# A change to a kernel

A Trainium2 kernel in Tile. Each change is traced through the code before it is run; then its result is given, and at the end why.

## The inputs

From the reference program:

~~~python
D_MODEL = 1024
BATCH = 1
SEQ = 256
DEPTH = 1
DN_HEADS = 4
DN_HEAD_DIM = 128
DN_WIDTH = DN_HEADS * DN_HEAD_DIM
DN_CONV = 4
DN_CHUNK = 64
MB_HEADS = 8
MB_HEAD_DIM = 64
MB_WIDTH = MB_HEADS * MB_HEAD_DIM
MB_BLOCK = 256
MB_TOPK = 3
MB_QCHUNK = 32
N_BRANCH = 2
IN_COLS = 4 * DN_WIDTH + 2 * DN_HEADS + 4 * MB_WIDTH + N_BRANCH * D_MODEL
NORM_EPS = 1e-6
kernel_name = 'hybrid_deltanet_moba_gated_block'
_drawn_inputs = setup_inputs
def setup_inputs(seed: int = 0) -> dict:
    key = jax.random.key(seed)
    ks = jax.random.split(key, 16)
    nrm = jax.random.normal
    d = D_MODEL
    dt = jnp.exp(jax.random.uniform(ks[9], (DEPTH, DN_HEADS), minval=np.log(1e-3), maxval=np.log(1e-1)))
    return {
        'x': nrm(ks[0], (BATCH, SEQ, d), jnp.float32),
        'c': nrm(ks[1], (BATCH, d), jnp.float32),
        'w_ada': nrm(ks[2], (DEPTH, d, 3 * d), jnp.float32) * (0.5 * d ** -0.5),
        'b_ada': nrm(ks[3], (DEPTH, 3 * d), jnp.float32) * 0.1,
        'g_pre': 1.0 + 0.02 * nrm(ks[4], (DEPTH, d), jnp.float32),
        'g_post': 1.0 + 0.02 * nrm(ks[5], (DEPTH, d), jnp.float32),
        'w_in': nrm(ks[6], (DEPTH, d, IN_COLS), jnp.float32) * d ** -0.5,
        'conv_w': nrm(ks[7], (DEPTH, DN_CONV, 3 * DN_WIDTH), jnp.float32) * DN_CONV ** -0.5,
        'a_log': jnp.log(jax.random.uniform(ks[8], (DEPTH, DN_HEADS), minval=1.0, maxval=16.0)),
        'dt_bias': dt + jnp.log(-jnp.expm1(-dt)),
        'dn_norm_g': 1.0 + 0.02 * nrm(ks[10], (DEPTH, DN_HEAD_DIM), jnp.float32),
        'w_proj_dn': nrm(ks[11], (DEPTH, DN_WIDTH, d), jnp.float32) * DN_WIDTH ** -0.5,
        'w_proj_mb': nrm(ks[12], (DEPTH, MB_WIDTH, d), jnp.float32) * MB_WIDTH ** -0.5,
        'w_out': nrm(ks[13], (DEPTH, d, d), jnp.float32) * d ** -0.5,
    }
def setup_inputs(seed=0):
    import zlib
    import numpy as np
    out = dict(_drawn_inputs(seed))
    spreads = {}
    factors = {'g_pre': 5.577, 'g_post': 60.422, 'dn_norm_g': 27.069}
    for name, (base, spread) in spreads.items():
        noise = np.random.default_rng([zlib.crc32(name.encode()), seed]).standard_normal(out[name].shape)
        drawn = base * np.exp(spread * noise) if base else spread * noise
        out[name] = jnp.asarray(drawn.astype(out[name].dtype))
    for name, factor in factors.items():
        out[name] = (out[name] * factor).astype(out[name].dtype)
    return out
~~~

## The kernel

This version passes the check below. Parts that the changes do not touch are left out, as marked.

~~~python
from contextlib import ExitStack
import numpy as np
import concourse.bass as bass
import concourse.tile as tile
from concourse import mybir
from concourse._compat import with_exitstack
F32 = mybir.dt.float32
F32R = mybir.dt.float32r
AF = mybir.ActivationFunctionType
ALU = mybir.AluOpType
AX = mybir.AxisListType
PSUM = bass.MemoryType.PSUM
DRAM = bass.MemoryType.DRAM
P = 128
D = 1024
S = 256
KT = D // P
NT = S // P
H = 4
MH = 8
MD = 64
EPS = 1e-6
BA0 = 2048
MQ0, MK0, MV0, MZ0 = 2056, 2568, 3080, 3592
MG0 = 4104
SCALE = MD ** -0.5
PSI_C, PSI_B1, PSI_B2, PSI_GP, PSI_CW, PSI_GD, PSI_AL, PSI_DT, PSI_N = 0, 8, 16, 24, 32, 80, 81, 89, 97
C_U, C_M, C_BD, C_L16, C_AM, C_E, C_EO, C_N = 0, 128, 256, 320, 384, 768, 784, 786
BIG = 1e30
VW = 264
WARM1, WARM2, ACTSQ = 5, 0, 0
class Machine:
    PARTS = ("PE", "ACT", "DVE", "POOL", "SP")
    HOP = 210.0
    TABLES = {AF.Silu: 1, AF.Sqrt: 2, AF.Exp: 3, AF.Tanh: 3}
    TABLE_LOAD = 1300.0
    WINDOW = 3413.0
    PATIENCE = 300.0
    MARGIN = 2000.0
    ENTER, BETWEEN, LEAVE = 95.0, 220.0, (0.0, 0.0, 330.0, 255.0, 230.0, 212.0)
    BOOST = dict(ada=507800, ada0=-84600, ada1=-229100, ada2=-176400, ada3=33700, ada4=17000, ada5=-100, ada6=4400, ada7=19000, att=-18800, att0=1700, att1=1900, att2=438100, att3=484600, att4=70600, att5=113200, att6=-12600, att7=73000, beta=1810900, conv=-368600, conv0=283600, conv1=27700, conv2=-1253500, conv3=-399400, conv4=90600, conv5=-25500, cut=-36900, cut0=-61200, cut2=1703200, cut3=-600, cut4=-51600, cut5=16900, cut6=242800, cut7=78700, decay=717100, decay0=-621600, decay1=18200, fin0=-5800, fin1=-27400, first=987500, first0=-26800, first1=4700, first2=158400, first4=-188300, first5=45900, first6=46700, first7=-442300, gemm=-3700, gemm0=478300, gemm1=20100, gemm10=-26600, gemm11=-22600, gemm12=7400, gemm13=-14000, gemm14=-113500, gemm15=48600, gemm2=3336700, gemm3=1370100, gemm4=420300, gemm5=1447200, gemm6=-155800, gemm7=-42200, gemm8=1239600, gemm9=752300, gram=-20100, gram0=353000, gram1=-4500, mod=2552200, mod0=-72000, mod1=-104400, mod2=-51400, mod3=16100, mod4=-18000, mod5=-131300, mod6=-13600, mod7=90200, norm=256900, norm0=431600, norm1=681900, norm2=-1900, norm3=105600, norm4=26300, norm5=108700, out0=-203100, out0_0=-1033500, out0_3=900, out0_4=-400, out0_5=-1659900, out1=-179100, out1_0=-213400, out1_2=23500, out1_3=123700, out1_4=-28500, out1_5=-3807900, out1_6=-131200, out1_7=-26100, prep=-50500, proj=-1564100, proj0=631700, proj1=328300, proj2=57700, proj3=59300, proj4=-1000, proj5=-48200, proj6=-94200, proj7=-273900, quad=101700, rec=747000, start=-60100, subst=900, tail=-2029500, x=-20700)
    def __init__(self, nc):
        self.engines = dict(zip(self.PARTS, (nc.tensor, nc.scalar, nc.vector, nc.gpsimd, nc.sync)))
        self.ops = []
        self.past = {}
        self.stage("start")
    def stage(self, name, unit=""):
        self.name = name, unit
        self.boost = self.BOOST.get(name, 0.0) + self.BOOST.get(f"{name}{unit}", 0.0) * (unit != "")
    def engine(self, part):
        return _Engine(self, part)
    @staticmethod
    def region(ap):
        dims = list(ap.ap)
        if ap.space == DRAM:
            return ap.name, 0, 1, 1
        row, parts = dims[0]
        mask = 1
        for stride, size in reversed(dims[1:]):
            if stride:
                m = mask
                for i in range(1, size):
                    mask |= m << (i * stride)
        return ap.name, ap.offset // row, ap.offset // row + parts, mask << (ap.offset % row)
    def depend(self, op, ap, write, whole_bank):
        name, p0, p1, mask = self.region(ap)
        if name.startswith(("in_", "out_")):
            return
        bank = ap.space == PSUM
        if whole_bank:
            p0, p1, mask = 0, P, (1 << 512) - 1
        kept = []
        for o, q0, q1, m, w in self.past.get(name, ()):
            hit = q0 < p1 and p0 < q1 and m & mask
            cross = bank and (op["part"] == "PE") != (o["part"] == "PE")
            if o is not op and (w or write) and (hit or cross):
                op["deps"][o["n"]] = (o, "data" if w and hit else op["deps"].get(o["n"], (0, "anti"))[1])
            if not (write and p0 <= q0 and q1 <= p1 and not m & ~mask):
                kept.append((o, q0, q1, m, w))
        kept.append((op, p0, p1, mask, write))
        self.past[name] = kept
    def record(self, part, method, args, kw):
        op = dict(n=len(self.ops), part=part, method=method, args=args, kw=kw, deps={}, boost=self.boost, stage=self.name[0], unit=f"{self.name[0]}{self.name[1]}")
        out = kw.get("out", args[0] if args else None)
        outs = [a for a in (out, kw.get("accum_out")) if a is not None]
        ins = [a for a in list(args) + list(kw.values()) if isinstance(a, bass.AP) and not any(a is o for o in outs)]
        for a in ins:
            self.depend(op, a, False, False)
        for a in outs:
            self.depend(op, a, True, part == "PE" and kw.get("start", False))
        op["table"] = next((self.TABLES[a] for a in args if part == "ACT" and type(a) is AF and a in self.TABLES), 0)
        op["cost"], op["late"] = self.price(part, method, out, ins, args, kw)
        small = part == "PE" and method != "transpose" and min(list(ins[0].ap)[0][1], list(out.ap)[0][1]) <= 64
        op["mode"] = self.kind(ins[0], out) if small and method != "transpose" else 0
        op["heat"] = 0.25 if small and op["cost"] <= 80 else 0.5 if small else 1.0
        op["banks"] = sorted({a.name for a in [*outs, *ins] if part != "PE" and a.space == PSUM})
        self.ops.append(op)
        return op
    @staticmethod
    def kind(l, out):
        k, m = list(l.ap)[0][1], list(out.ap)[0][1]
        return 3 if k > 64 else 2 if m > 64 else 5 if k <= 32 else 4
    def turn(self, a, b):
        return 0.0 if a == b else self.ENTER if a == 0 else self.BETWEEN if b else self.LEAVE[a]
    @staticmethod
    def behind(op, others):
        for o in others:
            op["deps"].setdefault(o["n"], (o, "order"))
    @staticmethod
    def price(part, method, out, ins, args, kw):
        def free(ap):
            n = 1
            for _, size in list(ap.ap)[1:]:
                n *= size
            return n
        n = free(out)
        psum = any(a.space == PSUM for a in [out, *ins])
        if method == "dma_start":
            held = n * 4 * list(out.ap)[0][1] / 400.0
            return (50.0, 1900.0 + held) if part == "ACT" else (max(held, 450.0), 1900.0)
        if part == "PE":
            if method == "transpose":
# ... lines 123 to 126 left out
            if min(k, m) > 64:
                return max(n * 4 / 2.4 + 4, 140.0), 60.0
            return (32.0 if min(k, m) <= 32 else 1.8 * n if k == m else n * 2 / 2.4 + 2), 60.0
        if part == "ACT":
            held = sum(isinstance(kw.get(a), bass.AP) for a in ("bias", "scale", "accum_out"))
            return n * 0.833 + (50 if psum else 94) + 93 * held, 0.0
        if part == "DVE":
# ... lines 134 to 137 left out
            if method == "tensor_tensor_reduce":
                return (n + 66) / 0.96 + 60 * sum(isinstance(kw[a], bass.AP) for a in ("scale", "scalar")), 127.0
            if method == "scalar_tensor_tensor":
                return (n + 66) / 0.96 + 60 * isinstance(args[2], bass.AP), 127.0
            single = method == "tensor_copy" or method.startswith("tensor_scalar")
            held = 60 * (method == "tensor_scalar_mul" and isinstance(args[2], bass.AP))
            return ((n / 2 if single and not psum else n) + 66) / 0.96 + held, 127.0
        return n * 1.8 + 60, 60.0
    def wait(self, o, u, kind):
        if kind == "order":
            return 0.0
        if o["part"] == u["part"] and o["method"] != "dma_start":
            return 0.0 if kind == "anti" or o["part"] == "PE" else 130.0 if o["part"] == "ACT" else o["late"]
        return self.HOP + (o["late"] if kind == "data" or o["part"] == "PE" or o["method"] == "dma_start" else 0.0)
    def schedule(self):
        ops = self.ops
        users = [[] for _ in ops]
        for op in ops:
            for d, kind in op["deps"].values():
                users[d["n"]].append((op, kind))
        for op in reversed(ops):
            op["rank"] = op["cost"] + max((u["rank"] + self.wait(op, u, kind) for u, kind in users[op["n"]]), default=0.0)
        free = dict.fromkeys(self.PARTS, 600.0)
        table = 0
        window, busy, slow, mode, heavy = 0, 0.0, 2, 0, False
        left = [len(op["deps"]) for op in ops]
        ready = {p: [] for p in self.PARTS}
        used = {}
        def since(o):
            return max([o["from"], *(used[b][0] for b in o["banks"] if b in used and used[b][1] != o["part"])])
        for op in ops:
            op["from"] = 0.0
            if not left[op["n"]]:
                ready[op["part"]].append(op)
        for _ in ops:
            best = None
            for p in self.PARTS:
                if ready[p]:
                    t = max(free[p], min(since(o) for o in ready[p]))
                    if best is None or t < best[0]:
                        best = (t, p)
# ... lines 179 to 181 left out
            if p == "PE":
                share = busy / max(t - window * self.WINDOW, 1000.0)
                heavy = share < (0.75 if heavy else 0.6)
                if heavy:
                    able = [o for o in able if o["heat"] == 1 and since(o) <= t] or able
            o = max((o for o in able if since(o) <= t), key=key)
            soon = max((o for o in able if since(o) <= t + self.PATIENCE), key=key)
            if since(soon) + self.PATIENCE < t + o["cost"] and key(soon)[0] > key(o)[0] + self.MARGIN:
                o, t = soon, since(soon)
            ready[p].remove(o)
            if o["table"] and o["table"] != table:
                t = max(t, free[p] + self.TABLE_LOAD)
                table = o["table"]
            held = o["cost"]
            if p == "PE":
                while t >= (window + 1) * self.WINDOW:
# ... lines 198 to 207 left out
            for u, kind in users[o["n"]]:
                u["from"] = max(u["from"], t + held + self.wait(o, u, kind))
                left[u["n"]] -= 1
                if not left[u["n"]]:
                    ready[u["part"]].append(u)
        return sorted(ops, key=lambda o: (o["t"], o["n"]))
    def issue(self):
        for o in self.schedule():
            o["ins"] = getattr(self.engines[o["part"]], o["method"])(*o["args"], **o["kw"])
class _Engine:
    def __init__(self, machine, part):
        self.machine, self.part = machine, part
    def __getattr__(self, method):
        return lambda *args, **kw: self.machine.record(self.part, method, args, kw)
@with_exitstack
def block_kernel(ctx: ExitStack, tc: tile.TileContext, I, out):
    nc = tc.nc
    M = Machine(nc)
    T, A, V, G, DQ = (M.engine(p) for p in Machine.PARTS)
    add, sub, mul = ALU.add, ALU.subtract, ALU.mult
    pool = ctx.enter_context(tc.tile_pool(name="sb", bufs=1))
    ps = ctx.enter_context(tc.tile_pool(name="ps", bufs=1, space=PSUM))
# ... lines 230 to 234 left out
    def mem(shape, name, dtype=F32, tag=None):
        n = 1
        for d in shape[1:]:
            n *= d
        tag = tag or name
        if tag not in places:
            places[tag] = [pool.tile([P, sizes.get(tag, n)], dtype, name=f"{tag}_{i}") for i in range(counts.get(tag, 1))]
            turn[tag] = 0
        t = places[tag][turn[tag] % len(places[tag])]
        turn[tag] += 1
        v = t[: shape[0], :n]
        if len(shape) > 2:
            names = "abcd"[: len(shape) - 1]
            v = v.rearrange(f"p ({' '.join(names)}) -> p {' '.join(names)}", **dict(zip(names[1:], shape[2:])))
        return v
    banks = {tag: [ps.tile([P, 512], F32, name=f"bank_{tag}{i}") for i in range(n)] for tag, n in (("g", 2), ("d", 3), ("m", 3))}
    def bank(tag, name):
        n = turn[tag] = turn.get(tag, -1) + 1
        return banks[tag][n % len(banks[tag])]
    def mm(o, l, r, first, last=True):
        return T.matmul(o, l, r, start=first, stop=last, skip_group_check=True)
    def woven(ap):
        return ap.rearrange("p (q b a) -> p q a b", b=16, a=2)
    def lies(ap):
        return ap.rearrange("p (q a b) -> p q a b", b=16, a=2)
    def mmw(o, l, r, first, last=True):
        q = dict(a=2, b=16)
        return mm(o.rearrange("p (q b a) -> p q b a", **q), l, r.rearrange("p (q a b) -> p q b a", **q), first, last)
    def tok(t):
        return slice(t * P, (t + 1) * P)
    def v4(ap):
        return ap.rearrange("p (h c) -> p h c", h=H)
    def v2(ap):
        return ap.rearrange("p (i c) -> p i c", i=2)
    loads = []
    def load(dst, src):
        op = DQ.dma_start(dst, src)
        M.behind(op, loads[-1:])
        loads.append(op)
    def raw(name, i, cuts=1):
        src = I[name][i]
        t = mem([P, D], f"r_{name}{i}", tag="raw")
        n = D // cuts
        for c in range(cuts):
            load(t[:, c * n : (c + 1) * n], src[:, c * n : (c + 1) * n])
        return t
    def split(t, name, cuts=1, width=D):
        hi = mem([P, width], f"h_{name}", F32R, tag="whi")
        lo = mem([P, width], f"l_{name}", F32R, tag="wlo")
        n = width // cuts
        for c in range(cuts):
            cs = slice(c * n, (c + 1) * n)
            A.copy(hi[:, cs], t[:, cs])
            V.tensor_sub(lo[:, cs], t[:, cs], hi[:, cs])
        return hi, lo
    pr = mem([P, PSI_N + P], "pr")
    load(pr, I["small"])
    ident = pr[:, PSI_N : PSI_N + P]
# ... lines 293 to 297 left out
    def pieces_of(n):
        return (slice(0, 512), slice(512, D)) if n == 2 * KT - 1 else (slice(0, D),)
    def cuts(k, i):
        return 2 if k == KT - 1 or k == i == 0 else 1
    def load_k(k):
        for n in (2 * k, 2 * k + 1):
            wss[n] = mem([P, D], f"wss{n}", tag="wss")
            for c in pieces_of(n):
                load(wss[n][:, c], I["wss"][n][:, c])
        w1[k] = [raw("w1", 2 * k + i, cuts(k, i)) for i in range(2)]
# ... lines 308 to 313 left out
    first = A.activation(sc, pr[:, PSI_C : PSI_C + 8], AF.Silu)
# ... lines 315 to 356 left out
    V.tensor_mul(b2g, b2g, pr[:, PSI_GP : PSI_GP + 8])
    def ada(k):
        gp, b1 = pr[:, PSI_GP + k : PSI_GP + k + 1], pr[:, PSI_B1 + k : PSI_B1 + k + 1]
        for part in range(2):
            w, to = wss[2 * k + part], ab[:, k, part : part + 1]
            so_far = b2g[:, k : k + 1] if part else b1
            for c in pieces_of(2 * k + part):
                V.tensor_tensor_reduce(
                    out=w[:, c], in0=w[:, c], in1=scb[:, c], scale=gp if part else 1.0, scalar=so_far,
                    op0=mul, op1=add, accum_out=to,
                )
                so_far = to
    def h_ops(k):
        hf = mem([P, S], f"hf{k}", tag="cv")
        for h in (hhi[k], hf):
            A.activation(lies(h), lies(xT[:, k]) if k else woven(xb[0][:, 0:S]), AF.Identity, bias=ab[:, k, 0:1], scale=ab[:, k, 1:2])
        V.tensor_sub(hlo[k], hf, hhi[k])
    def phase1(k, parts):
        for j in range(16):
            whi, wlo = parts[j // 8]
            c = tok(j % 8)
            a = acc1[j // 2][:, (j % 2) * S : (j % 2 + 1) * S]
            mmw(a, whi[:, c], hhi[k], k == 0 and j % 2 == 0, False)
            mmw(a, whi[:, c], hlo[k], False, False)
            mmw(a, wlo[:, c], hhi[k], False, k == KT - 1)
    for k in range(KT):
        if k > 0:
            load_k(k)
        M.stage("ada", k)
        ada(k)
        M.stage("mod", k)
        h_ops(k)
        M.stage("cut", k)
        parts = [split(w1[k][i], f"w{k}{i}", cuts(k, i)) for i in range(2)]
        M.stage("first", k)
        phase1(k, parts)
    M.stage("rest")
    cst = mem([P, C_N], "cst")
    load(cst, I["cst"])
    U = cst[:, C_U : C_U + P]
    MNEG = cst[:, C_M : C_M + P]
    BD = cst[:, C_BD : C_BD + 64]
    L16 = cst[:, C_L16 : C_L16 + 64]
    AM = cst[:, C_AM : C_AM + 384]
    E16 = cst[:, C_E : C_E + 16]
    EO = cst[:, C_EO : C_EO + 2]
    kq = mem([P, H, 2, S], "kq", tag="xT")
    vT = mem([P, H, S], "vT", tag="vT")
    mqT = mem([P, 4, S], "mqT", tag="mq")
    mkT = mem([P, 4, S], "mkT", tag="mk")
    mv = mem([P, NT, 512], "mv", tag="mv")
    szd = mem([P, NT, H * P], "szd")
    szm = mem([P, H, S], "szm")
    gts = [mem([P, 2, 2, S], f"gts{i}", tag="wss") for i in range(4)]
    silus, exps = [], []
    def ev_copy(dst):
        return lambda b: A.copy(dst, v2(b))
    def ev_tanh(dst):
        return lambda b: exps.append(A.activation(dst, v2(b), AF.Tanh, scale=0.5))
    def ev_silu(dst):
        return lambda b: silus.append(A.activation(dst, b.rearrange("p (i t c) -> p i t c", i=2, t=NT), AF.Silu))
    zd, zm = szd.rearrange("p t (h c) -> p h t c", h=H), szm.rearrange("p h (t c) -> p h t c", t=NT)
    jobs = [ev_silu(zd[:, 0:2]), ev_silu(zd[:, 2:4]), ev_silu(zm[:, 0:2]), ev_silu(zm[:, 2:4])]
    jobs += [ev_copy(mkT[:, 0:2]), ev_copy(mkT[:, 2:4]), ev_copy(mv[:, :, 0:256]), ev_copy(mv[:, :, 256:512])]
    jobs += [ev_tanh(gts[m // 2][:, m % 2]) for m in range(8)]
    gate = []
    order = []
    def gate_part(k):
        t = raw("wg", k)
        if k == 0:
            gate.append(mem([P, D], "acg", tag="vT"))
            V.tensor_scalar_mul(gate[0], t, sc[:, 0:1])
        else:
            V.scalar_tensor_tensor(gate[0], t, sc[:, k : k + 1], gate[0], op0=mul, op1=add)
    lg = mem([P, 2, NT, H], "lg")
    lgw = mem([P, 2, NT, H], "lgw")
    def gemm_v():
        bs = [bank(tag, f"v{t}") for t, tag in enumerate("gm")]
        for k0, k1 in ((0, 3), (3, 6), (6, 8)):
            n = (k1 - k0) * VW
# ... lines 437 to 439 left out
            for t in range(NT):
                for k in range(k0, k1):
                    o, c = bs[t][:, 0:VW], slice((k - k0) * VW, (k - k0 + 1) * VW)
                    turns = [(hhi, whi), (hlo, whi), (hhi, wlo)]
                    for n, (l, r) in enumerate(turns):
                        rv = r[:, c].rearrange("p (a b) -> p b a", a=2)
                        last = mm(o.rearrange("p (b a) -> p b a", a=2), l[k][:, tok(t)], rv, k == n == 0, k == KT - 1 and n == 2)
                        op = op if n else last
                    M.behind(op, order[-1:])
                    order.append(last)
        for t in range(NT):
            A.copy(lgw[:, :, t], bs[t][:, 256:VW].rearrange("p (n h) -> p n h", n=2))
            A.copy(mv[:, t, 0:256], bs[t][:, 0:256])
    def gemm(i):
        b = bank("g", f"g{i}")
        for j in range(2):
            whi, wlo = split(raw("w2", 2 * i + j - 2 * (i > 6)), f"w2{i}{j}")
            for k in range(KT):
                if i == 7:
                    kk, t = 4 * j + k // 2, k % 2
                    c = slice((k // 2) * 256, (k // 2 + 1) * 256)
                    o, h, l = b[:, t * 256 : (t + 1) * 256], hhi[kk][:, tok(t)], hlo[kk][:, tok(t)]
                    op = mmw(o, h, whi[:, c], kk == 0 and t == 0, False)
                    mmw(o, l, whi[:, c], False, False)
                    last = mmw(o, h, wlo[:, c], False, kk == KT - 1)
                else:
                    o = b[:, j * S : (j + 1) * S]
                    op = mmw(o, whi[:, tok(k)], hhi[k], j == 0 and k == 0, False)
                    mmw(o, whi[:, tok(k)], hlo[k], False, False)
                    last = mmw(o, wlo[:, tok(k)], hhi[k], False, k == KT - 1)
                M.behind(op, order[-1:])
                order.append(last)
        jobs[i](b)
    M.stage("conv")
    for i in range(2):
        A.copy(mqT[:, 2 * i : 2 * i + 2], v2(acc1[i]))
    cvs = {}
    def conv_src(j):
        return acc1[2 + j // 2][:, (j % 2) * S : (j % 2 + 1) * S]
    def conv_tap(j, i):
        return pr[:, PSI_CW + j * 4 + i : PSI_CW + j * 4 + i + 1]
    def conv0(n):
        for j in (2 * n, 2 * n + 1):
            cvs[j] = mem([P, S], f"cv{j}", tag="cv")
            A.activation(cvs[j], conv_src(j), AF.Copy, scale=conv_tap(j, 3))
    def conv1(n):
        for i in (2, 1, 0):
            d = 3 - i
            for j in (2 * n, 2 * n + 1):
                V.scalar_tensor_tensor(cvs[j][:, d:S], conv_src(j)[:, 0 : S - d], conv_tap(j, i), cvs[j][:, d:S], op0=mul, op1=add)
    def conv2(n):
        for j in (2 * n, 2 * n + 1):
            dst = kq[:, j, 0] if j < 4 else (kq[:, j - 4, 1] if j < 8 else vT[:, j - 8])
            silus.append(A.activation(dst, cvs[j], AF.Silu))
    for n in range(6):
        M.stage("conv", n)
        conv0(n)
        conv1(n)
        conv2(n)
    M.stage("gemm")
    for i in (0, 6, *range(1, 6), *range(7, 16)):
        M.stage("gemm", i)
        gemm_v() if i == 6 else gemm(i)
    M.stage("prep")
    V.stream_shuffle(lg.rearrange("p n t h -> p (n t h)"), lgw.rearrange("p n t h -> p (n t h)"), [16 * (i % 2) + i // 2 for i in range(32)])
    sm = mem([P, 13, 8], "sm")
    beta, z, w, q8, g8, gc, eng, sk, rk, b2, kd, rq, _ = (sm[:, i] for i in range(13))
    lga, lgb = lg[:, 1].rearrange("p t h -> p (t h)"), lg[:, 0].rearrange("p t h -> p (t h)")
    V.tensor_add(lga, lga, pr[:, PSI_DT : PSI_DT + 8])
    lgf = lg.rearrange("p n t h -> p (n t h)")
    ex = mem([P, 32], "ex")
    V.scalar_tensor_tensor(ex[:, 0:16], lgf, -1.0, lgf, op0=mul, op1=ALU.min)
    V.tensor_scalar_min(ex[:, 16:24], lgb, 0.0)
    V.tensor_copy(ex[:, 24:32], pr[:, PSI_AL : PSI_AL + 8])
    M.stage("norm")
    ss = mem([P, 2, 8], "ss")
    ktok = mem([P, H, P], "ktok")
    for n in range(2):
        for t in range(NT):
            M.stage("norm", 2 * n + t)
            pt = bank("d", f"kt{n}{t}")
            for h in range(H):
                T.transpose(pt[:, tok(h)], kq[:, h, n, tok(t)], ident)
            if n == 0 and t == 0:
                V.tensor_copy(ktok, v4(pt))
            for h in range(H):
                A.activation(pt[:, tok(h)], pt[:, tok(h)], AF.Square, accum_out=ss[:, n, 4 * t + h : 4 * t + h + 1])
    M.stage("norm")
    V.tensor_scalar_add(ss, ss, EPS)
    root = A.activation(ss, ss, AF.Sqrt)
    M.behind(root, silus)
    M.behind(A.activation(ex, ex, AF.Exp), [root])
    V.tensor_copy(sk, ss[:, 0])
    V.reciprocal(ss, ss)
    V.tensor_copy(rk, ss[:, 0])
    V.tensor_scalar_mul(rq, ss[:, 1], P ** -0.5)
    r8 = mem([P, 8, P], "r8", tag="r8")
    for t in range(NT):
        M.stage("norm", 4 + t)
        pt = bank("d", f"vt{t}")
        for h in range(H):
            T.transpose(pt[:, tok(h)], vT[:, h, tok(t)], ident)
        V.tensor_tensor(r8[:, 4 * t : 4 * t + 4], v4(pt), sk[:, 4 * t : 4 * t + 4].unsqueeze(2).to_broadcast([P, H, P]), mul)
    M.stage("att")
    obh = mem([P, 2, H, S], "obh", F32R)
    obl = mem([P, 2, H, S], "obl", F32R)
    halves = (slice(0, 64), slice(64, 128))
    rs = mem([P, MH, 2], "rs")
    mx = mem([P, MH, 2], "mx")
    cut = ((0, slice(0, 128)), (1, slice(128, 384)))
    pex = {}
    def scores(pair):
        M.stage("att", pair)
        banks_ = {h: bank("m", f"s{h}") for h in (2 * pair, 2 * pair + 1)}
        turns = []
        for q, k in ((slice(0, P), slice(0, P)), (slice(P, S), slice(0, S))):
            for h, s_ in banks_.items():
                pp = halves[h % 2]
                op = mm(s_[:, 0:128] if q.start == 0 else s_[:, 128:384], mqT[pp, pair, q], mkT[pp, pair, k], q.start == 0)
                op["cost"] = 107.0 if q.start == 0 else 213.0
                M.behind(op, turns[-1:])
                turns.append(op)
        for h, s_ in banks_.items():
            sms = mem([P, 384], f"sms{h}", tag="sms")
            for t, c in cut:
                V.tensor_tensor_reduce(out=sms[:, c], in0=s_[:, c], in1=AM[:, c], scale=1.0, scalar=-3e38, op0=add, op1=ALU.max, accum_out=mx[:, h, t : t + 1])
            V.tensor_scalar_mul(mx[:, h], mx[:, h], -SCALE)
            e = mem([P, 384], f"pex{h}", tag="pex")
            for t, c in cut:
                ex_ = A.activation(lies(e[:, c]), woven(sms[:, c]), AF.Exp, bias=mx[:, h, t : t + 1], scale=SCALE, accum_out=rs[:, h, t : t + 1])
                M.behind(ex_, [root])
                exps.append(ex_)
            V.reciprocal(rs[:, h], rs[:, h])
            for t, c in cut:
                A.activation(e[:, c], e[:, c], AF.Copy, scale=rs[:, h, t : t + 1])
            pex[h] = e
    def values(pair):
        M.stage("att", 4 + pair)
        pts, turns = [], []
        pair_ = [bank("m", f"pt{h}") for h in (2 * pair, 2 * pair + 1)]
        for h, pt in zip((2 * pair, 2 * pair + 1), pair_):
            for i in range(3):
                op = T.transpose(pt[:, tok(i)], pex[h][:, tok(i)], ident)
                M.behind(op, turns[-1:])
                turns.append(op)
        for h, pt in zip((2 * pair, 2 * pair + 1), pair_):
            pT = mem([P, 384], f"pT{h}", tag="sms")
            A.copy(pT, pt[:, 0:384])
            pts.append(pT)
        o = bank("m", f"po_m{pair}")
        for i in range(2):
            vc = slice((2 * pair + i) * MD, (2 * pair + i + 1) * MD)
            mm(o[halves[i], 0:S], mv[:, 0, vc], pts[i][:, 0:S], True, False)
        for i in range(2):
            vc = slice((2 * pair + i) * MD, (2 * pair + i + 1) * MD)
            mm(o[halves[i], P:S], mv[:, 1, vc], pts[i][:, S : S + P], False, True)
        obm = mem([P, S], f"obm{pair}", tag="obm")
        V.tensor_mul(obm, o[:, 0:S], szm[:, pair])
        A.copy(lies(obh[:, 1, pair]), woven(obm))
        V.tensor_sub(lies(obl[:, 1, pair]), woven(obm), lies(obh[:, 1, pair]))
    scores(0)
    for pair in range(4):
        if pair < 3:
            scores(pair + 1)
        values(pair)
    M.stage("beta")
    V.tensor_scalar_add(beta, ex[:, 0:8], 1.0)
    e8 = ex[:, 8:16]
    V.tensor_scalar_add(z, e8, 2.0)
    V.reciprocal(beta, beta)
    V.reciprocal(z, z)
    V.tensor_mul(beta, beta, ex[:, 16:24])
    V.tensor_mul(z, z, e8)
    V.tensor_mul(b2, rk, rk)
    V.tensor_mul(w, z, z)
    V.tensor_mul(b2, b2, beta)
    V.tensor_scalar_mul(q8, w, 1.0 / 15)
    for n in (13, 11, 9, 7, 5, 3):
        V.scalar_tensor_tensor(q8, q8, 1.0 / n, w, op0=add, op1=mul)
    V.scalar_tensor_tensor(q8, q8, 1.0, z, op0=add, op1=mul)
    V.tensor_scalar_max(z, lga, 0.0)
    V.scalar_tensor_tensor(q8, q8, 2.0, z, op0=mul, op1=add)
    V.scalar_tensor_tensor(g8, q8, -1.0, ex[:, 24:32], op0=mul, op1=mul)
    pg = bank("d", "pg")
    mm(pg[:, 0:8], U, g8, True)
    mm(pg[:, 8:12], ones, g8[:, 0:4], False)
    V.tensor_copy(gc, pg[:, 0:8])
    V.tensor_sub(kd[:, 0:4], pg[:, 8:12], gc[:, 0:4])
    A.activation(kd[:, 0:4], kd[:, 0:4], AF.Exp)
    A.activation(eng[:, 4:8], gc[:, 4:8], AF.Exp)
    V.tensor_mul(kd[:, 0:4], kd[:, 0:4], b2[:, 0:4])
    V.tensor_scalar_mul(eng[:, 4:8], eng[:, 4:8], -1.0)
    M.stage("decay")
    gr = mem([P, 8], "gr", F32R)
    gs = mem([P, 2, 8], "gs")
    V.tensor_copy(gr, g8)
    V.tensor_copy(gs[:, 0], gr)
    V.tensor_sub(gs[:, 1], g8, gs[:, 0])
    DT = mem([P, 8, P], "DT", tag="DT")
    qg = mem([P, H, P], "qg")
    for t in range(NT):
        M.stage("decay", t)
        gb = bank("d", f"gb{t}")
        ug = (obl, obh)[t][:, 0].rearrange("p h (n i) -> p n h i", n=2)
        for n in range(2):
            V.tensor_tensor(
                ug[:, n], U.unsqueeze(1).to_broadcast([P, H, P]),
                gs[:, n, 4 * t : 4 * t + 4].unsqueeze(2).to_broadcast([P, H, P]), mul,
            )
            mm(v4(gb), onesr, ug[:, n], n == 0, n == 1)
        for h in range(H):
            th = 4 * t + h
            V.scalar_tensor_tensor(DT[:, th], gb[:, tok(h)], gc[:, th : th + 1], MNEG, op0=sub, op1=ALU.min)
        A.activation(DT[:, 4 * t : 4 * t + 4], DT[:, 4 * t : 4 * t + 4], AF.Exp)
        if t == 1:
            A.activation(qg, v4(gb), AF.Exp)
    M.stage("gram")
    AT = mem([P, 8, P], "AT", tag="AT")
    QT = mem([P, 8, P], "QT")
    for t in range(NT):
        M.stage("gram", t)
        for h2 in range(2):
            pt = bank("d", f"gr{t}{h2}")
            ptv = pt.rearrange("p (h n c) -> p h n c", h=2, n=2)
            for hh in range(2):
                h = 2 * h2 + hh
                mm(ptv[:, hh], kq[:, h, 0, tok(t)], kq[:, h, :, tok(t)], hh == 0)
            for hh in range(2):
                th = 4 * t + 2 * h2 + hh
# ... lines 669 to 671 left out
    V.tensor_mul(qg, qg, kq[:, :, 1, P:S])
    M.stage("subst")
    ad = mem([P, 8, 16], "ad", tag="jk")
    for q in range(4):
        qs, c = slice(32 * q, 32 * q + 32), 32 * q
        A.mul(ad[qs], AT[qs, :, c : c + 16], EO[qs, 0:1])
        V.scalar_tensor_tensor(ad[qs], AT[qs, :, c + 16 : c + 32], EO[qs, 1:2], ad[qs], op0=mul, op1=add)
    bt = mem([P, 8, 64], "bt", tag="bt")
    for q in range(2):
        hp = slice(64 * q, 64 * q + 64)
        V.tensor_tensor(bt[hp], AT[hp, :, hp], L16[hp].unsqueeze(1).to_broadcast([64, 8, 64]), mul)
    X1 = mem([P, 8, 32], "X1", tag="vs")
# ... lines 684 to 686 left out
    for j in range(15):
        n = 15 - j
        row = mem([P, 8, n], f"row{j}", tag="cv")
        V.stream_shuffle(row, ad[:, :, j + 1 :], [j + i // 16 * 16 for i in range(32)])
        V.tensor_tensor(tm[:, :, 0:n], row, X16[:, :, j : j + 1].to_broadcast([P, 8, n]), mul)
        V.tensor_sub(X16[:, :, j + 1 :], X16[:, :, j + 1 :], tm[:, :, 0:n])
    M.stage("quad")
    TT = mem([P, 8, P], "TT", tag="DT")
    TN = mem([P, 8, 64], "TN", tag="vT")
# ... lines 696 to 701 left out
    )
    def quad(name, cols_, f, n):
        b = bank("d", name)
        bv = b.rearrange("p (t c) -> p t c", t=8)
        for th in range(8):
            for q, c in enumerate(cols_):
                l, r = f(th, q)
                mm(bv[c, th, 0:n], l, r, th == 0)
        return bv
    def flip(dst, src):
        V.transpose(dst.rearrange("p t i -> p (t i)"), src.rearrange("p t i -> p (t i)"))
    flip(TN, T6)
    def eo(ap, e):
        return ap.rearrange("p t (b e i) -> p t b e i", b=2, e=2)[:, :, :, e]
    def eov(ap):
        return ap[:, :, 0:32].rearrange("p t (b i) -> p t b i", b=2)
    p1 = quad("p1", halves, lambda th, q: (bt[halves[q], th], eo(TN, 0)[halves[q], th]), 32)
    V.tensor_copy(X1, p1[:, :, 0:32])
    p2 = quad("p2", halves, lambda th, q: (T6[halves[q], th], X1[halves[q], th]), 32)
    V.tensor_tensor(eo(TN, 0), eo(TN, 0), eov(p2), sub)
    flip(T6, TN)
    lo32, hi32 = (slice(0, 32), slice(64, 96)), (slice(32, 64), slice(96, 128))
    X2 = mem([P, 8, 32], "X2", tag="S1")
    p1 = quad("p1b", hi32, lambda th, q: (AT[lo32[q], th, hi32[q]], TN[lo32[q], th, 0:32]), 32)
    for q in range(2):
        (V.tensor_copy if q else A.copy)(X2[hi32[q]], p1[hi32[q], :, 0:32])
    p2 = quad("p2b", hi32[:1], lambda th, q: (T6[hi32[q], th, 32:64], X2[hi32[q], th]), 32)
    p3 = quad("p3b", lo32, lambda th, q: (X2[hi32[q], th], T6[hi32[q], th, 32:64]), 32)
    A.mul(TN[32:64, :, 0:32], p2[32:64, :, 0:32], -1.0)
    V.tensor_scalar_mul(T6[0:32, :, 32:64], p3[0:32, :, 0:32], -1.0)
    V.tensor_scalar_mul(T6[64:96, :, 32:64], p3[64:96, :, 0:32], -1.0)
    G.memset(TT[64:128, :, 0:64], 0.0)
    X4 = mem([P, 8, 64], "X4", tag="bt")
    b = bank("d", "p1c")
    for th in range(8):
        mm(b[64:128, th * 64 : (th + 1) * 64], AT[0:64, th, 64:128], TN[0:64, th], th == 0)
    A.copy(X4[64:128], b[64:128].rearrange("p (t c) -> p t c", t=8))
    V.tensor_copy(TT[0:64, :, 0:64], T6[0:64])
    V.tensor_copy(TT[64:128, :, 64:128], T6[64:128])
    b = bank("d", "p2c")
    for th in range(8):
        mm(b[0:64, th * 64 : (th + 1) * 64], X4[64:128, th], T6[64:128, th], th == 0)
    A.mul(TT[0:64, :, 64:128], b[0:64].rearrange("p (t c) -> p t c", t=8), -1.0)
    M.stage("rec")
    vn = mem([P, 8, P], "vn", tag="x8")
    vs = mem([P, H, P], "vs", tag="vs")
    S1 = mem([P, H, P], "S1", tag="S1")
    on = mem([P, 2, H, P], "on", tag="AT")
    so = mem([P, 8], "so")
    def hb(ap):
        return ap.unsqueeze(2).to_broadcast([P, H, P])
    def mmh(dst, l, r, first=True, last=True):
        for h in range(H):
            mm(dst[:, tok(h)], l(h), r(h), first and h == 0, last)
    def o_sq(po, t):
        for h in range(H):
            jk = mem([P, P], f"jo{t}{h}", tag="jk")
            A.activation(jk, po[:, tok(h)], AF.Square, accum_out=so[:, 4 * t + h : 4 * t + h + 1])
    def o_out(po, t):
        V.tensor_tensor(on[:, t], v4(po), hb(so[:, 4 * t : 4 * t + 4]), mul)
        pt = banks["d"][(place + 2 * t) % 3]
        for h in range(H):
            T.transpose(pt[:, tok(h)], on[:, t, h], ident)
        ob = mem([P, H, P], f"ob{t}", tag="bt")
        gd = pr[:, PSI_GD : PSI_GD + 1]
        V.tensor_tensor(lies(ob.rearrange("p h c -> p (h c)")), woven(pt), woven(szd[:, t]), mul)
        A.activation(obh[:, 0, :, tok(t)], ob, AF.Copy, scale=gd)
        V.scalar_tensor_tensor(obl[:, 0, :, tok(t)], ob, gd, obh[:, 0, :, tok(t)], op0=mul, op1=sub)
    pv = bank("d", "pv0")
    mmh(pv, lambda h: TT[:, h], lambda h: r8[:, h])
    V.tensor_tensor(vs, v4(pv), hb(kd[:, 0:4]), mul)
    V.tensor_tensor(vn[:, 0:4], v4(pv), hb(b2[:, 0:4]), mul)
    pS = bank("d", "pS")
    mmh(pS, lambda h: ktok[:, h], lambda h: vs[:, h])
    A.copy(S1, v4(pS))
    pk = bank("d", "pk")
    mmh(pk, lambda h: kq[:, h, 0, P:S], lambda h: S1[:, h])
    for h in range(H):
        V.scalar_tensor_tensor(r8[:, 4 + h], pk[:, tok(h)], eng[:, 4 + h : 5 + h], r8[:, 4 + h], op0=mul, op1=add)
    po0 = bank("d", "po0")
    mmh(po0, lambda h: QT[:, h], lambda h: vn[:, h])
    o_sq(po0, 0)
    pv1 = bank("d", "pv1")
    place = turn["d"]
    mmh(pv1, lambda h: TT[:, 4 + h], lambda h: r8[:, 4 + h])
    V.tensor_tensor(vn[:, 4:8], v4(pv1), hb(b2[:, 4:8]), mul)
    po1 = bank("d", "po1")
    mmh(po1, lambda h: qg[:, h], lambda h: S1[:, h], last=False)
    mmh(po1, lambda h: QT[:, 4 + h], lambda h: vn[:, 4 + h], first=False)
    o_sq(po1, 1)
# ... lines 792 to 810 left out
    def out_mm(m, n):
        whi, wlo = wo[m]
        t, c0, c1 = pieces[n]
        last = M.name
        M.stage(*((f"out{t}", f"_{m}") if t or m < 6 else ("fin0",)))
        o = outs[n][:, 0 : c1 - c0]
        mmw(o, mh[m][:, tok(t)], whi[:, c0:c1], m == 0, False)
        mmw(o, ml[m][:, tok(t)], whi[:, c0:c1], False, False)
        mmw(o, mh[m][:, tok(t)], wlo[:, c0:c1], False, m == 7)
        M.stage(*last)
# ... lines 821 to 838 left out
        V.scalar_tensor_tensor(ml[m], mf, 0.5, mh[m], op0=mul, op1=sub)
# ... lines 840 to 881 left out
def _cols(v):
    return np.ascontiguousarray(v.reshape(-1, P).T)
def _pack(x, c, w_ada, b_ada, g_pre, g_post, w_in, conv_w, a_log, dt_bias, dn_norm_g, w_proj_dn, w_proj_mb, w_out):
# ... lines 885 to 891 left out
    rep = lambda v: np.broadcast_to(np.tile(v, 2)[None], (P, 8))
# ... lines 893 to 931 left out
def kernel(**inputs):
    import concourse.bacc as bacc
    from concourse.bass_utils import run_bass_kernel_spmd
    arrays = _pack(**inputs)
    nc = bacc.Bacc("TRN2", target_bir_lowering=False, num_devices=1)
    I = {n: nc.dram_tensor(f"in_{n}", a.shape, F32, kind="ExternalInput").ap() for n, a in arrays.items()}
    out = nc.dram_tensor("out_0", (S, D), F32, kind="ExternalOutput").ap()
    with tile.TileContext(nc) as tc:
        block_kernel(tc, I, out)
    r = run_bass_kernel_spmd(nc, [{f"in_{n}": a for n, a in arrays.items()}], core_ids=[0])
    return r.results[0]["out_0"].reshape(1, S, D)
~~~

## The check

Each version is built for the chip and then run in the instruction-level simulator with its race detector on. The run must end, and the outputs must be finite and agree with the reference within bounds. A version can fail by a data race, a semaphore race, a deadlock, NaN or inf, wrong values, a read of memory that it has not written, or a refusal by the build. The simulator fills memory that was never written with NaN and refuses most reads of bytes that still belong to an earlier tile. Tile gives a tile its slot at its first write; tiles of one tag take their slots in the order in which the code first writes them, while other ready work may be reordered; a deadlock over slots is found when the kernel is built.

## Change 1, to the kernel above

~~~diff
--- before.py
+++ after.py
@@ -38,7 +38,7 @@
     PATIENCE = 300.0
     MARGIN = 2000.0
     ENTER, BETWEEN, LEAVE = 95.0, 220.0, (0.0, 0.0, 330.0, 255.0, 230.0, 212.0)
-    BOOST = dict(ada=507800, ada0=-84600, ada1=-229100, ada2=-176400, ada3=33700, ada4=17000, ada5=-100, ada6=4400, ada7=19000, att=-18800, att0=1700, att1=1900, att2=438100, att3=484600, att4=70600, att5=113200, att6=-12600, att7=73000, beta=1810900, conv=-368600, conv0=283600, conv1=27700, conv2=-1253500, conv3=-399400, conv4=90600, conv5=-25500, cut=-36900, cut0=-61200, cut2=1703200, cut3=-600, cut4=-51600, cut5=16900, cut6=242800, cut7=78700, decay=717100, decay0=-621600, decay1=18200, fin0=-5800, fin1=-27400, first=987500, first0=-26800, first1=4700, first2=158400, first4=-188300, first5=45900, first6=46700, first7=-442300, gemm=-3700, gemm0=478300, gemm1=20100, gemm10=-26600, gemm11=-22600, gemm12=7400, gemm13=-14000, gemm14=-113500, gemm15=48600, gemm2=3336700, gemm3=1370100, gemm4=420300, gemm5=1447200, gemm6=-155800, gemm7=-42200, gemm8=1239600, gemm9=752300, gram=-20100, gram0=353000, gram1=-4500, mod=2552200, mod0=-72000, mod1=-104400, mod2=-51400, mod3=16100, mod4=-18000, mod5=-131300, mod6=-13600, mod7=90200, norm=256900, norm0=431600, norm1=681900, norm2=-1900, norm3=105600, norm4=26300, norm5=108700, out0=-203100, out0_0=-1033500, out0_3=900, out0_4=-400, out0_5=-1659900, out1=-179100, out1_0=-213400, out1_2=23500, out1_3=123700, out1_4=-28500, out1_5=-3807900, out1_6=-131200, out1_7=-26100, prep=-50500, proj=-1564100, proj0=631700, proj1=328300, proj2=57700, proj3=59300, proj4=-1000, proj5=-48200, proj6=-94200, proj7=-273900, quad=101700, rec=747000, start=-60100, subst=900, tail=-2029500, x=-20700)
+    BOOST = dict(ada=-69600, ada0=-2800, ada1=280900, ada2=39500, ada4=58800, ada5=167300, ada6=-75400, ada7=436400, att=100, att0=56900, att1=59200, att2=12900, att3=-881300, att4=1255300, att5=-400, att6=133200, att7=-53200, beta=-2263800, conv=-17900, conv0=-48600, conv1=-2319400, conv2=-1165900, conv4=69700, conv5=-82800, cut=130300, cut0=-738000, cut1=465200, cut2=-77600, cut3=11200, cut4=104800, cut5=-175700, cut6=59600, cut7=34000, decay=-343400, decay0=-438800, decay1=56300, fin0=700, fin1=-228600, first=81000, first0=-133400, first1=-30500, first2=300, first3=-13500, first4=-9600, first5=64000, first6=107500, first7=58300, gate0=124600, gate2=-21800, gate3=18400, gate4=-28300, gate5=36800, gate6=551900, gate7=-480000, gemm=-1195600, gemm0=11500, gemm1=44300, gemm10=-392100, gemm11=-80400, gemm12=1407500, gemm13=-73400, gemm14=-3700, gemm15=125800, gemm2=-24500, gemm3=-27900, gemm4=-202100, gemm5=2700, gemm6=48100, gemm7=-334500, gemm8=-1938900, gemm9=-133900, gram=-83100, gram1=400, mod=659400, mod0=-2400, mod1=-30000, mod3=-22500, mod4=-7300, mod5=1600, mod6=175100, mod7=-1900, norm=112900, norm0=-55000, norm1=25000, norm2=-92600, norm3=-58700, norm4=-79300, norm5=417800, out0=8800, out0_0=-331300, out0_1=-12600, out0_2=-191600, out0_3=469000, out0_4=66800, out0_5=-122100, out1=71700, out1_1=-672900, out1_2=1195600, out1_3=3200, out1_4=302700, out1_5=-473000, out1_6=170200, out1_7=-49700, prep=-500, proj=480600, proj0=229000, proj1=19400, proj2=21400, proj3=-1033500, proj4=225800, proj5=-138300, proj6=-265700, proj7=-425800, quad=264000, rec=503100, rest=-300, start=-23900, subst=63300, tail=-100, x=-66300)
     def __init__(self, nc):
         self.engines = dict(zip(self.PARTS, (nc.tensor, nc.scalar, nc.vector, nc.gpsimd, nc.sync)))
         self.ops = []
@@ -548,21 +548,24 @@
     mx = mem([P, MH, 2], "mx")
     cut = ((0, slice(0, 128)), (1, slice(128, 384)))
     pex = {}
-    def scores(pair):
-        M.stage("att", pair)
-        banks_ = {h: bank("m", f"s{h}") for h in (2 * pair, 2 * pair + 1)}
+    def scores(group):
+        M.stage("att", group)
+        heads = range(4 * group, 4 * group + 4)
+        b0, b1, b2_ = (bank("m", f"s{group}{i}") for i in range(3))
+        places_ = {h: (b2_[:, h % 4 * 128 : h % 4 * 128 + 128], (b0, b1)[h % 4 // 2][:, h % 2 * 256 : h % 2 * 256 + 256]) for h in heads}
         turns = []
-        for q, k in ((slice(0, P), slice(0, P)), (slice(P, S), slice(0, S))):
-            for h, s_ in banks_.items():
-                pp = halves[h % 2]
-                op = mm(s_[:, 0:128] if q.start == 0 else s_[:, 128:384], mqT[pp, pair, q], mkT[pp, pair, k], q.start == 0)
-                op["cost"] = 107.0 if q.start == 0 else 213.0
-                M.behind(op, turns[-1:])
-                turns.append(op)
-        for h, s_ in banks_.items():
+        for pair in (2 * group, 2 * group + 1):
+            for t, (q, k) in enumerate(((slice(0, P), slice(0, P)), (slice(P, S), slice(0, S)))):
+                for h in (2 * pair, 2 * pair + 1):
+                    pp = halves[h % 2]
+                    op = mm(places_[h][t], mqT[pp, pair, q], mkT[pp, pair, k], h % 4 == 0 if t == 0 else h % 2 == 0)
+                    op["cost"] = 107.0 if t == 0 else 213.0
+                    M.behind(op, turns[-1:])
+                    turns.append(op)
+        for h in heads:
             sms = mem([P, 384], f"sms{h}", tag="sms")
             for t, c in cut:
-                V.tensor_tensor_reduce(out=sms[:, c], in0=s_[:, c], in1=AM[:, c], scale=1.0, scalar=-3e38, op0=add, op1=ALU.max, accum_out=mx[:, h, t : t + 1])
+                V.tensor_tensor_reduce(out=sms[:, c], in0=places_[h][t], in1=AM[:, c], scale=1.0, scalar=-3e38, op0=add, op1=ALU.max, accum_out=mx[:, h, t : t + 1])
             V.tensor_scalar_mul(mx[:, h], mx[:, h], -SCALE)
             e = mem([P, 384], f"pex{h}", tag="pex")
             for t, c in cut:
@@ -573,35 +576,35 @@
             for t, c in cut:
                 A.activation(e[:, c], e[:, c], AF.Copy, scale=rs[:, h, t : t + 1])
             pex[h] = e
-    def values(pair):
-        M.stage("att", 4 + pair)
-        pts, turns = [], []
-        pair_ = [bank("m", f"pt{h}") for h in (2 * pair, 2 * pair + 1)]
-        for h, pt in zip((2 * pair, 2 * pair + 1), pair_):
+    def values(group):
+        M.stage("att", 4 + group)
+        heads = range(4 * group, 4 * group + 4)
+        for h in heads:
+            pt = bank("m", f"pt{h}")
             for i in range(3):
-                op = T.transpose(pt[:, tok(i)], pex[h][:, tok(i)], ident)
+                T.transpose(pt[:, tok(i)], pex[h][:, tok(i)], ident)
+            A.copy(pex[h], pt[:, 0:384])
+        ob_ = bank("m", f"po_m{group}")
+        turns = []
+        for t in range(2):
+            for h in heads:
+                pair = h // 2
+                o = ob_[halves[h % 2], pair % 2 * S + t * P : pair % 2 * S + S]
+                vc = slice(h * MD, (h + 1) * MD)
+                r = pex[h][:, 0:S] if t == 0 else pex[h][:, S : S + P]
+                op = mm(o, mv[:, t, vc], r, t == 0 and h % 4 < 2, t == 1)
                 M.behind(op, turns[-1:])
                 turns.append(op)
-        for h, pt in zip((2 * pair, 2 * pair + 1), pair_):
-            pT = mem([P, 384], f"pT{h}", tag="sms")
-            A.copy(pT, pt[:, 0:384])
-            pts.append(pT)
-        o = bank("m", f"po_m{pair}")
-        for i in range(2):
-            vc = slice((2 * pair + i) * MD, (2 * pair + i + 1) * MD)
-            mm(o[halves[i], 0:S], mv[:, 0, vc], pts[i][:, 0:S], True, False)
-        for i in range(2):
-            vc = slice((2 * pair + i) * MD, (2 * pair + i + 1) * MD)
-            mm(o[halves[i], P:S], mv[:, 1, vc], pts[i][:, S : S + P], False, True)
-        obm = mem([P, S], f"obm{pair}", tag="obm")
-        V.tensor_mul(obm, o[:, 0:S], szm[:, pair])
-        A.copy(lies(obh[:, 1, pair]), woven(obm))
-        V.tensor_sub(lies(obl[:, 1, pair]), woven(obm), lies(obh[:, 1, pair]))
-    scores(0)
-    for pair in range(4):
-        if pair < 3:
-            scores(pair + 1)
-        values(pair)
+        for pair in (2 * group, 2 * group + 1):
+            M.stage("att", 6 + pair)
+            o = ob_[:, pair % 2 * S : pair % 2 * S + S]
+            obm = mem([P, S], f"obm{pair}", tag="obm")
+            V.tensor_mul(obm, o, szm[:, pair])
+            A.copy(lies(obh[:, 1, pair]), woven(obm))
+            V.tensor_sub(lies(obl[:, 1, pair]), woven(obm), lies(obh[:, 1, pair]))
+    for group in range(2):
+        scores(group)
+        values(group)
     M.stage("beta")
     V.tensor_scalar_add(beta, ex[:, 0:8], 1.0)
     e8 = ex[:, 8:16]
~~~

### Trace

1. The diff, hunk by hunk.
- Hunk 1: `BOOST` gets new values. They alter the order in which `Machine.schedule` issues ready work.
- Hunk 2: `scores` handles four heads with three "m" banks. `b2_` takes four [128,128] score blocks. `b0` and `b1` each take two [128,256] blocks. The `start` flags and the `in0` of `tensor_tensor_reduce` change.
- Hunk 3: `values` handles four heads. `pT` (tag "sms") is gone and `A.copy` writes back into `pex[h]`. One bank `ob_` holds two pairs. The `M.behind` chain moves from the transposes to the value matmuls.
- Hunk 3, end: the loop becomes `scores(group)`, `values(group)` for two groups.

2. Slots of "pex". `mem` hands out fixed tiles in rotation, `places[tag][turn[tag] % len(places[tag])]`. The `counts` lines are left out.
- The passing order is scores(0), scores(1), values(0), so `pex` 0 to 3 are all written before `pex[0]` is read. At least four places exist.
- The new code holds four live: heads 0-3, then 4-7 after `values(0)` has recorded its reads. `depend` then gives the overwrite an "anti" edge.
- Each `sms` is written and consumed by `Exp` within one trip of `for h in heads`, so any count suffices. No new tile is allocated.

3. Bank rotation on "m", three banks. Let n be the turn at `scores(0)`.
- b0 = n, b1 = n+1, b2_ = n+2: distinct.
- pt0..pt3 = n, n+1, n+2, n (mod 3). `ob_` = n+7, which is n+1.
- Group 1 starts at n+8 = n+2: b0 = n+2, b1 = n, b2_ = n+1, the bank of the previous `ob_`.
- Is a live bank overwritten? pt0 follows the reduces on b0, pt3 follows `A.copy(pex[0], ...)`, and the new b2_ follows both `V.tensor_mul(obm, o, ...)`. The line `cross = bank and (op["part"] == "PE") != (o["part"] == "PE")` records each of these edges, for the whole bank.
- Total calls on "m" were 4 × (2+2+1) = 20 and are now 2 × 8 = 16. Later users see a shifted rotation, still one of three whole banks.

4. Score placements for group 0, from `places_`.
- h=0: `b2_[:, 0:128]`, `b0[:, 0:256]`. h=1: `b2_[:, 128:256]`, `b0[:, 256:512]`.
- h=2: `b2_[:, 256:384]`, `b1[:, 0:256]`. h=3: `b2_[:, 384:512]`, `b1[:, 256:512]`.
- All lie inside 512 columns. Shapes match `cut`: 128 columns for t=0, 256 for t=1.

5. Score flags. Issue order under `turns`: h0t0 (start, b2_), h1t0, h0t1 (start, b0), h1t1, h2t0, h3t0, h2t1 (start, b1), h3t1.
- Each bank gets one start, on its first matmul, whose output covers all 128 partitions.
- The Trainium skill, "PSUM — Partial Sum Buffer", states that a start clears the written-bits of the bank on the quadrants written, and that a later matmul without start overwrites where the bit is clear. Columns are disjoint, so each block is overwritten once. The values are right if the writes do not collide.

6. Do two row tiles write one bank?
- `pp = halves[h % 2]` and the operands are `mqT[pp, pair, q]`, `mkT[pp, pair, k]`. Even heads contract over partitions 0:64, odd heads over 64:128.
- The Trainium skill, "TensorE: Matmul & The Clock Gate", states that the operands' start partition fixes the row tile, and that matmuls on distinct row groups run concurrently, starting a few nanoseconds apart.
- Before the change: `banks_ = {h: bank("m", ...)}` gave each head its own bank. A bank saw both matmuls from one row tile only. The costs 107 and 213 are half the four-pass length, which fits a pair meant to overlap.
- After the change: h0t0 (rows 0:64) writes `b2_[:, 0:128]` and the very next matmul, h1t0 (rows 64:128), writes `b2_[:, 128:256]`. Both outputs span partitions 0:128, so all four quadrants of one bank are shared.
- The same holds for h0t1/h1t1 on b0, h2t0/h3t0 on b2_, h2t1/h3t1 on b1, and again in group 1: eight adjacent pairs.

7. What stands between h0t0 and h1t0?
- `M.behind(op, turns[-1:])` adds at most an "order" edge, for which `wait` returns 0.0. It fixes issue order only and emits no instruction.
- `depend` adds an edge because the start marks the whole bank, but that too is only issue order. `cross` is false for two PE ops.
- Tile gives two TensorE instructions queue order only, and no read by another engine lies between them to force a wait. Other PE work may be scheduled in between, but no line requires it.
- The PSUM page of step 5 warns that different row tiles cannot access one bank at the same time, that software must synchronize them, and that such writes into one bank and quadrant raise the collision error at four or more fp32 columns. These outputs have 128 and 256 columns.
- Matmuls start and end in program order, yet that does not keep their writes apart in time. This is a PSUM bank conflict on `b2_`, first at h0t0/h1t0.

8. Value matmuls, group 0. All contract over 128 partitions, with 64 output partitions: column tiles, which may share a bank.
- t=0: h0 `ob_[0:64, 0:256]` start; h1 `ob_[64:128, 0:256]` start; h2 `ob_[0:64, 256:512]`; h3 `ob_[64:128, 256:512]`.
- h0's start clears quadrants 0-1, h1's clears quadrants 2-3. h2 and h3 find clear bits and overwrite.
- t=1: h0 `[0:64, 128:256]`, h1 `[64:128, 128:256]`, h2 `[0:64, 384:512]`, h3 `[64:128, 384:512]` accumulate on set bits. No start follows. `vc = h*64` equals the old `(2*pair+i)*MD`. The sums are correct.

9. In-place `A.copy(pex[h], pt[:, 0:384])`. It reads all three transposed blocks, so it follows the three transposes that read `pex[h]`, by data edges. ScalarE reading PSUM and writing SBUF is legal. The layout equals the old `pT`: `[0:S]` for t=0, `[S:S+P]` for t=1.

10. Removed transpose chain and new order. The transposes of one head write disjoint columns and use the full array; their bank is guarded by the edges of step 3. `BOOST` only ranks ready work, and unknown stages `att8`, `att9` fall to `.get(..., 0.0)`. The name `b2_` does not shadow `b2`. Parts of `schedule` are left out and are not relied on.

11. Weighing. Slots, flags, indices and the value path close on printed lines. The one open fault is steps 6-7: score matmuls from row tiles 0:64 and 64:128 now write the same bank and quadrants with queue order alone, in eight adjacent pairs. It arises before any value-stage work. The uncertainty is whether the check reports it as a race, refuses it at build, or lets it through. Forecast: a PSUM bank conflict between the two row tiles on `b2_`.

Verdict before the run: it fails with a data race (chance of passing: 24 in 100).

### Result

The version failed with a data race.

~~~text
PsumBankConflict: PSUM bank conflict (core 0): PE WRITE(bank_m2_70) and the earlier PE WRITE(bank_m2_70) both use PSUM bank 7, partitions 0-31, and nothing orders them: the earlier instruction is PE instruction #735 and engine PE is only synchronized with PE instructions through #725. PSUM collision: two Tensor Engine matmuls from different row tiles (stationary operands at SBUF partitions 0 and 64, tiling mode 64x128) write the same PSUM bank quadrant (partitions 0-127 and 0-127) without ordering. The PE array runs different row tiles of one tiling mode concurrently; on trn2 this is NRT error 1004 (PSUM_COLLISION) at 4 or more fp32 columns per matmul and silently wrong sums at 1-2 columns.
Prior Instruction I-1208 :  PE Matmult wait:S[Activation_49]>=116 out=[dt.float32@bank_m2_70_set:[[512, 128], [1, 128]]] in=[dt.float32@mk_0_131_set:[[1024, 64], [1, 128]], dt.float32@mq_0_130_set:[[1024, 64], [1, 128]]] start_tensor_calc=True stop_tensor_calc=True tile_size=(64, 128) tile_position=(0, 0) 
Current Instruction I-1209 :  PE Matmult out=[dt.float32@bank_m2_70_set+128:[[512, 128], [1, 128]]] in=[dt.float32@mk_0_131_set+65536:[[1024, 64], [1, 128]], dt.float32@mq_0_130_set+65536:[[1024, 64], [1, 128]]] start_tensor_calc=False stop_tensor_calc=True tile_size=(64, 128) tile_position=(64, 0) 
~~~

## Trying a fix

Steps 6-7 found this: I-1208 is h0t0 at tile_position (0, 0), I-1209 is h1t0 at (64, 0), both on bank_m2_70, which is `b2_`. Even and odd heads need separate banks; a fourth bank, from "d", gives each row tile two.

~~~diff
--- before.py
+++ after.py
@@ -553,5 +553,6 @@
         heads = range(4 * group, 4 * group + 4)
         b0, b1, b2_ = (bank("m", f"s{group}{i}") for i in range(3))
-        places_ = {h: (b2_[:, h % 4 * 128 : h % 4 * 128 + 128], (b0, b1)[h % 4 // 2][:, h % 2 * 256 : h % 2 * 256 + 256]) for h in heads}
+        b3 = bank("d", f"s{group}3")
+        places_ = {h: ((b2_, b3)[h % 2][:, h % 4 // 2 * 128 : h % 4 // 2 * 128 + 128], (b0, b1)[h % 2][:, h % 4 // 2 * 256 : h % 4 // 2 * 256 + 256]) for h in heads}
         turns = []
         for pair in (2 * group, 2 * group + 1):
@@ -559,5 +560,5 @@
                 for h in (2 * pair, 2 * pair + 1):
                     pp = halves[h % 2]
-                    op = mm(places_[h][t], mqT[pp, pair, q], mkT[pp, pair, k], h % 4 == 0 if t == 0 else h % 2 == 0)
+                    op = mm(places_[h][t], mqT[pp, pair, q], mkT[pp, pair, k], h % 4 < 2)
                     op["cost"] = 107.0 if t == 0 else 213.0
                     M.behind(op, turns[-1:])
~~~

Even heads now write only `b2_` and `b0`, odd heads only `b3` and `b1`; each bank's first matmul carries the start, and columns stay disjoint. Reuse by the other row tile follows reads by another engine. The new risk is the "d" rotation shifted by two calls: `place` is taken from `turn["d"]` and follows it, but left-out lines may not. No bank is added. A fault hidden in the value path remains possible, though steps 8-9 hold. Chance of passing: 87 in 100.

The patched version passed the check.

The run confirms that separate banks for even and odd heads remove the conflict, and that the new `values`, the start flags and `BOOST` agree with the reference; it was not run on a chip. The patch cures the fault, since neighbouring matmuls of different row tiles write different banks, so no wait between them is needed. It gives up packing four heads into three banks: each group also holds a "d" bank. No run tested the two-call shift of "d" alone.

## Why change 1 failed

The rule that decides the case stands in the message and in the Trainium skill, "PSUM — Partial Sum Buffer": different row tiles of one tiling mode may not write one bank quadrant unsynchronized.

In the kernel before the change, `banks_ = {h: bank("m", f"s{h}") ...}` protected the same alternating matmuls: one bank per head, refilled only after VectorE had read it.

A chip would be harmed: page and message both give error 1004 at four or more fp32 columns, and these outputs have 128 or 256 (not run on a chip).

The trace in hindsight. Steps 6 and 7 decided it and hold. The result settles step 11's doubt: the race detector reports the conflict at run time. It stops at one pair and says nothing of the others. Step 2 inferred four "pex" places from the passing order, since `counts` is left out; step 6's reading of costs 107 and 213 was a guess that nothing rested on. The patched version keeps the new `values` and `BOOST`, which supports steps 8 to 10 in the simulator only. No second fault showed.

To carry over. When a change packs several matmul outputs into one PSUM bank, compare the start partitions of their operands: matmuls from different row tiles of one tiling mode that write the same quadrants need separate banks, a real wait or an explicit drain, since issue order on TensorE does not separate them.
